# A change to a kernel

A Trainium2 kernel in raw Bass. Each change is traced through the code before it is run; then its result is given, and at the end why.

## The inputs

From the reference program:

~~~python
D_MODEL = 1024
BATCH = 1
SEQ = 256
DEPTH = 2
PLE_DIM = 256
NSA_HEADS = 8
NSA_HEAD_DIM = 64
NSA_GROUPS = 2
NSA_Q_PER_GROUP = NSA_HEADS // NSA_GROUPS
CMP_BLOCK = 32
CMP_STRIDE = 16
CMP_HIDDEN = 4 * NSA_HEAD_DIM
SLC_BLOCK = 64
N_SELECT = 16
WINDOW = 512
Q_BLOCK = 128
RET_HEADS = 4
RET_HEAD_DIM = 128
RET_CHUNK = 128
ROPE_BASE = 10000.0
D_FF = 4 * D_MODEL
EPS = 1e-6
MASK_VALUE = -1e30
FORCE_SCORE = 1e4
NSA_Q_W = NSA_HEADS * NSA_HEAD_DIM
NSA_KV_W = NSA_GROUPS * NSA_HEAD_DIM
NSA_GATE_W = 3 * NSA_HEADS
RET_W = RET_HEADS * RET_HEAD_DIM
IN_SPLITS = (NSA_Q_W, NSA_KV_W, NSA_KV_W, NSA_KV_W, NSA_KV_W, NSA_KV_W, NSA_KV_W, NSA_GATE_W,
             RET_W, RET_W, RET_W, RET_W, D_MODEL, D_MODEL)
D_IN = sum(IN_SPLITS)
HEAD_DIM = 64
MIX_WIDTH = D_MODEL
SB_WIDTH = MIX_WIDTH // 2
SB_HEADS = SB_WIDTH // HEAD_DIM
SSM_WIDTH = MIX_WIDTH - SB_WIDTH
SSM_GROUP = 16
SSM_GROUPS = SSM_WIDTH // SSM_GROUP
SSM_STATE = 64
DSA_HEADS = MIX_WIDTH // HEAD_DIM
def setup_inputs(seed=0):
    out = dict(first_inputs(seed))
    for name, value in second_inputs(seed + 1).items():
        if name != "x":
            out[name + "_2"] = value
    return out
def setup_inputs(seed=0):
    import zlib
    import numpy as np
    out = dict(_drawn_inputs(seed))
    spreads = {}
    factors = {'nsa_q_norm': 3.943,
     'nsa_k_norm': 3.636,
     'cmp_pos_k': 6.391,
     'cmp_pos_v': 2.844,
     'norm_ple': 3.099,
     'ssm_log_dt_2': 45.424,
     'ssm_lam_re_2': 64.0,
     'ssm_lam_im_2': 41.56,
     'ssm_b_re_2': 58.056,
     'ssm_b_im_2': 51.784,
     'ssm_c_re_2': 50.904,
     'ssm_c_im_2': 56.312,
     'ssm_b_glu_2': 53.031}
    for name, (base, spread) in spreads.items():
        noise = np.random.default_rng([zlib.crc32(name.encode()), seed]).standard_normal(out[name].shape)
        drawn = base * np.exp(spread * noise) if base else spread * noise
        out[name] = __import__('jax').numpy.asarray(drawn.astype(out[name].dtype))
    for name, factor in factors.items():
        out[name] = (out[name] * factor).astype(out[name].dtype)
    return out
~~~

## The kernel

This version passes the check below. Parts that the changes do not touch are left out, as marked.

~~~python
from contextlib import ExitStack
import numpy as np
import concourse.bass as bass
from concourse import mybir
F32 = mybir.dt.float32
F32R = mybir.dt.float32r
ALU = mybir.AluOpType
ACT = mybir.ActivationFunctionType
AX_X = mybir.AxisListType.X
P = 128
S = 256
TT = S // P
# ... lines 13 to 17 left out
BANK = 512
# ... lines 19 to 22 left out
HEADS, DH, GROUPS = 8, 64, 2
NCMP, CMP_STRIDE, CMP_LEN, CMP_HID = 16, 16, 32, 256
Z_Q, Z_KC, Z_VC, Z_KS, Z_VS, Z_KW, Z_VW, Z_GATE = 0, 512, 640, 768, 896, 1024, 1152, 1280
# ... lines 26 to 35 left out
IDX_HEADS, IDX_DIM, TOPK = 8, 32, min(256, S // 4)
# ... lines 37 to 52 left out
def constants():
# ... lines 54 to 56 left out
        lo, hi = CONST_AT[name]
# ... lines 58 to 75 left out
    put("cos", np.cos(ang.astype(np.float64)))
    put("sin", np.sin(ang.astype(np.float64)))
    put("own_rows", i[:, None] // 32 == np.arange(4)[None])
    put("suffix", i[:, None] >= i[None, :])
    put("ones", np.ones((P, P)))
    put("strict_keep", i[:, None] < i[None, :])
    put("strict_add", np.where(i[:, None] < i[None, :], 0.0, MASKED))
    put("rel", np.arange(S)[None, :] - P - i[:, None])
    put("fold", i[:, None] % 32 == np.arange(32)[None])
    return c
WIDE = [f"c{c}t{t}" for c in range(5) for t in range(TT)]
WIDE += [f"c{c}t{t}" for c in (5, 6, 7) for t in range(TT)] + ["c8t0", "o0", "c8t1"]
WIDE += [f"c9t{t}" for t in range(TT)] + ["o1", "yr0", "yr1"]
WIDE += [f"c10t{t}" for t in range(TT)] + [f"f{n}" for n in range(FB // 2)] + [f"g{n}" for n in range(4)]
# ... lines 90 to 96 stand in the diff
    order = [f"{pre}ff1.0"]
    for n in range(1, 8):
        order += [f"{pre}ff1.{n}", f"{pre}ff2.{n - 1}"]
# ... lines 100 to 104 left out
def _mlp_names(pre, n, kind):
    return [f"{pre}{kind}{i}" for i in range(n)]
# ... lines 107 to 137 left out
    def __init__(self, sem, per_layer, start=0):
        self.sem, self.per_layer, self.start = sem, per_layer, start
# ... lines 140 to 148 left out
        self.where, self.count, self.last = where, {}, None
    def up(self, signal, by=1):
        self.count[signal] = self.count.get(signal, 0) + by
        self.last = signal
        return signal.sem
    def at(self, signal, n):
        return self.where.value(signal, n)
# ... lines 156 to 160 left out
class Line:
    def __init__(self, banks, names, ready, saved):
        self.banks, self.names, self.ready, self.saved, self.at = banks, names, ready, saved, 0
    def next(self, name):
        assert self.names[self.at] == name, (self.names[self.at], name)
        self.at += 1
        return self.banks[(self.at - 1) % 2], self.at
    def nth_save(self, name):
        return self.names.index(name) + 3
# ... lines 170 to 174 left out
        self.mm, self.tp, self.next_tile, self.tile_done = mm, tp, next_tile, tile_done
# ... lines 176 to 187 left out
def program(nc, ctx, I, out):
# ... lines 189 to 208 left out
    psum = ctx.enter_context(nc.psum_tensor("psum", [P, 8 * BANK], F32))
    bank = [psum[:, b * BANK:(b + 1) * BANK] for b in range(8)]
    scores = psum[:, 4 * BANK:8 * BANK]
# ... lines 212 to 234 left out
    def part(lo, width, pattern=None, **sizes):
        ap = work[:, lo:lo + width]
        return ap.rearrange(pattern, **sizes) if pattern else ap
    qT = part(0, 1024, "p (b t) -> p b t", t=S)
    yaT = qT
# ... lines 240 to 250 left out
    for kind, j0, nj, place in W1_PARTS:
# ... lines 252 to 256 left out
    vz = part(7776, 256, "p (h d) -> p h d", d=DH)
    kcT = part(10784, 64, "p (g n) -> p g n", g=GROUPS)
    qn = part(6240, 1024, "p (t n) -> p t n", t=TT)
    pc = part(6240, 512, "p (t h n) -> p t h n", t=2, n=32)
    pcT = part(6752, 512, "p (b t) -> p b t", t=P)
# ... lines 262 to 267 left out
    ptb = [v.rearrange("p (b t) -> p b t", t=P) for v in (part(4096, 2048), tmp[:, 0:2048], part(4096, 2048))]
# ... lines 269 to 272 left out
    mx, sums, wts = tiny[:, 120:136], tiny[:, 136:152], tiny[:, 152:168]
# ... lines 274 to 316 left out
    BATCHES = [(0, 0, 4), (1, 0, 2), (1, 2, 2)]
    def batch_heads(b):
        _, h0, nh = BATCHES[b]
        return [4 * g + h for g in range(GROUPS) for h in range(h0, h0 + nh)]
    def batch_view(b):
        keys = (BATCHES[b][0] + 1) * P
# ... lines 323 to 329 left out
    def pe_kit(pe, st, wide_, aux_, tiles, splits, places):
        tile = {"at": 0, "owed": 0}
        def mm(o, lhsT, rhs, start, stop, signal=None):
            ins = pe.matmul(o, lhsT, rhs, start=start, stop=stop)
            if signal:
                ins.then_inc(st.up(signal), 1)
            elif tile["owed"]:
                ins.then_inc(st.up(tile_used, tile["owed"]), tile["owed"])
                tile["owed"] = 0
        def tp(o, in_, n=P, signal=None):
            ins = pe.transpose(o, in_, ident[0:n, 0:n])
            if signal:
                ins.then_inc(st.up(signal), 1)
            elif tile["owed"]:
                ins.then_inc(st.up(tile_used, tile["owed"]), tile["owed"])
                tile["owed"] = 0
        def next_tile(name, k, m):
            n = tile["at"]
            assert tiles[n] == name
            pe.wait_ge(tile_in[n % RING].sem, st.at(tile_in[n % RING], 16 * (n // RING + 1)))
            tile["at"] += 1
# ... lines 351 to 353 left out
        def turn_rows(names, source, ready=None, counts=(0, 0)):
# ... lines 355 to 398 left out
        def units_by_tile(line, names, w, col=0):
# ... lines 400 to 413 left out
            lo = w_lo[(tile["at"] - 1) % RING][:, 0:k * m].rearrange("p (k n) -> p k n", k=k)
# ... lines 415 to 438 left out
        def mlp(pre, turns, between=None, second_token=None, between_at=3):
# ... lines 440 to 455 left out
            def turn_hidden():
                for t in range(TT):
                    pe.wait_ge(wide_.saved.sem, st.at(wide_.saved, wide_.nth_save(f"{pre}f{t}")))
# ... lines 459 to 499 left out
            def ff2(n):
# ... lines 501 to 503 left out
                for q in range(4):
                    t, c = divmod(q, 2)
                    for k in range(4):
# ... lines 507 to 509 left out
                        tok, col = slice(t * P, (t + 1) * P), slice(c * BANK, (c + 1) * BANK)
# ... lines 511 to 524 left out
            assert tile["at"] == len(tiles) and not tile["owed"]
        return Kit(mm, tp, next_tile, tile_done, turn_rows, rows_by_tile, units_by_tile, rows_by_split, mlp, finish,
                   turn_token, project, next_split, wait_split, products)
    def pe_layer(pe, st):
        wide_, aux_ = wide.again(WIDE), aux.again(AUX)
        kit = pe_kit(pe, st, wide_, aux_, TILES, SPLITS, PLACES)
        mm, tp, next_tile, tile_done = kit.mm, kit.tp, kit.next_tile, kit.tile_done
        turn_rows, rows_by_tile = kit.turn_rows, kit.rows_by_tile
        def chunk(c, between=None, pieces={}):
            kit.rows_by_split(wide_, [f"c{c}t{t}" for t in range(TT)], f"in{c}", ht_split, (2, 4),
                              min(BANK, D_IN - c * BANK), between, pieces)
        def score_batch(b):
            t, h0, nh = BATCHES[b]
            view, keys = batch_view(b)
            if b:
                pe.wait_ge(exp_ready.sem, st.at(exp_ready, b))
            for n in range(nh):
                for kind in range(2):
                    for g in range(GROUPS):
                        last = n == nh - 1 and kind == g == 1
                        mm(view[:, (g * nh + n) * 2 + kind, :], qT[64 * g:64 * g + 64, h0 + n, t * P:(t + 1) * P],
                           kT[64 * g:64 * g + 64, kind, 0:keys], True, True, scores_ready if last else None)
        def turn_probs(b, n):
            if n == 0:
                pe.wait_ge(probs_ready.sem, st.at(probs_ready, b + 1))
            bk, nth = aux_.next(f"pt{b}.{n}")
            pe.wait_ge(aux_.saved.sem, st.at(aux_.saved, nth))
            for k in range(4):
# ... lines 553 to 572 stand in the diff
            for n, col in enumerate(pair):
                for t in range(TT):
                    tp(b[:, n * S + t * P:n * S + (t + 1) * P], z[:, t, col:col + P],
                       signal=aux_.ready if n == t == 1 else None)
        pe.wait_ge(small_in.sem, st.at(small_in, 16 * 9))
        b, nth = aux_.next("cols")
# ... lines 579 to 582 left out
        for c in range(3):
            chunk(c)
        pe.wait_ge(wide_.saved.sem, st.at(wide_.saved, wide_.nth_save("c1t1")))
        turn_pair("zc", (Z_KC, Z_VC))
        chunk(3)
        pe.wait_ge(aux_.saved.sem, st.at(aux_.saved, aux_.nth_save("zc")))
        pe.wait_ge(w1_in.sem, st.at(w1_in, 16 * len(W1_PARTS)))
        for kind in range(2):
# ... lines 591 to 603 left out
        pe.wait_ge(aux_.saved.sem, st.at(aux_.saved, aux_.nth_save("part1")))
        b, nth = aux_.next("hid")
        pe.wait_ge(aux_.saved.sem, st.at(aux_.saved, nth))
        for n in range(4):
            kind, half = divmod(n, 2)
# ... lines 609 to 611 left out
        pe.wait_ge(aux_.saved.sem, st.at(aux_.saved, aux_.nth_save("k")))
        score_batch(0)
        def compress():
            pe.wait_ge(aux_.saved.sem, st.at(aux_.saved, aux_.nth_save("hid")))
# ... lines 616 to 618 left out
            for kind in range(2):
                for half in range(2):
                    mm(b[:, kind * DH:(kind + 1) * DH], hidT[:, kind, half, :], w2[:, kind, half, :],
                       half == 0, half == 1, aux_.ready if kind == half == 1 else None)
        chunk(5, compress)
        def turn_compressed_key():
            pe.wait_ge(kc_ready.sem, st.at(kc_ready, 1))
            pe.wait_ge(aux_.saved.sem, st.at(aux_.saved, aux_.nth_save("w2")))
            b, nth = aux_.next("kcT")
            pe.wait_ge(aux_.saved.sem, st.at(aux_.saved, nth))
            tp(b[:, 0:P], kcd.rearrange("p u d -> p (u d)"), signal=aux_.ready)
        def compressed_scores(t):
# ... lines 631 to 640 stand in the diff
            pe.wait_ge(aux_.saved.sem, st.at(aux_.saved, nth))
            for n in range(4):
                tp(b[:, n * P:(n + 1) * P], pc[:, n // 2, 4 * (n % 2):4 * (n % 2) + 4, :].rearrange("p h n -> p (h n)"),
# ... lines 644 to 648 left out
        def turn_rotated(n):
            if n == 0:
                pe.wait_ge(rope_ready.sem, st.at(rope_ready, 1))
            a, t = divmod(n, 2)
            b, nth = aux_.next(f"rot{n}")
            pe.wait_ge(aux_.saved.sem, st.at(aux_.saved, nth))
            for h in range(RH):
                lo = (Z_RQ, Z_RK)[a] + h * RD
                tp(b[:, h * P:(h + 1) * P], z[:, t, lo:lo + RD], signal=aux_.ready if h == 3 else None)
        def retention_scores():
            pe.wait_ge(aux_.saved.sem, st.at(aux_.saved, aux_.nth_save("rot3")))
            pe.wait_ge(exp_ready.sem, st.at(exp_ready, 3))
            for h in range(RH):
                o = scores[:, h * BANK:h * BANK + 384]
                mm(o[:, 0:S], qkT[:, 1, h, 0:P], qkT[:, 0, h, :], True, True)
                mm(o[:, S:384], qkT[:, 1, h, P:S], qkT[:, 0, h, P:S], True, True, scores_ready if h == RH - 1 else None)
        def turn_p():
            b, nth = aux_.next("pT")
            pe.wait_ge(aux_.saved.sem, st.at(aux_.saved, nth))
            for k in range(2):
# ... lines 669 to 682 stand in the diff
        chunk(7, None, {(0, 1): lambda: compressed_scores(0), (0, 4): lambda: compressed_scores(1)})
        score_batch(2)
        chunk(8, first_token_values, {(0, 1): turn_compressed_probs, (0, 4): lambda: turn_probs(1, 0),
# ... lines 686 to 690 left out
        chunk(9, retention_scores, pieces)
        o, nth = wide_.next("o1")
# ... lines 693 to 696 left out
        for t in range(TT):
            o, nth = wide_.next(f"yr{t}")
            pe.wait_ge(wide_.saved.sem, st.at(wide_.saved, nth))
            for h in range(RH):
                v = [z[:, m, Z_RV + h * RD:Z_RV + (h + 1) * RD] for m in range(TT)]
                terms = [(inner[:, h, 0:P], v[0])] if t == 0 else [(inner[:, h, P:S], v[0]), (inner[:, h, S:384], v[1])]
                for n, (a, vv) in enumerate(terms):
# ... lines 704 to 711 stand in the diff
                pe.wait_ge(up_saved.sem, st.at(up_saved, first + n - 3))
            for k in range(4):
                if between and k == 2:
                    between()
                mm(scores[:, n * BANK:(n + 1) * BANK], xT[:, k, t * P:(t + 1) * P], w[:, k, c * BANK:(c + 1) * BANK],
                   k == 0, k == 3, up_ready if k == 3 else None)
        def turn_mixed(n):
            t, c = divmod(n, 2)
# ... lines 720 to 722 left out
            for k in range(4):
                lo = (4 * c + k) * P
                tp(b[:, k * P:(k + 1) * P], rows_t[:, t, lo:lo + P], signal=aux_.ready if k == 3 else None)
# ... lines 726 to 737 left out
        pe.wait_ge(aux_.saved.sem, st.at(aux_.saved, aux_.nth_save("yr1")))
# ... lines 739 to 769 left out
    def act_rsqrt(st, act, dst, src, scale, eps, signal=None, power=-0.5):
# ... lines 771 to 777 left out
    def act_norm(st, act, signal=None, power=-0.5, squares=gate_t):
# ... lines 779 to 782 left out
    def act_split(st, act, tiles, splits, name, halves=(0, 1)):
# ... lines 784 to 786 left out
        for h in halves:
            place = places[name][h]
# ... lines 789 to 802 left out
        n, nth = tiles.index(name), splits.index(name)
        signal, _ = lower_digits(name, splits)
# ... lines 805 to 809 left out
    def hidden_pairs(name):
        kind, _, num = name.rpartition(".")
        return (2 * int(num), 2 * int(num) + 1) if kind.endswith("ff1") else ()
    def act_relu(st, act, src, at, tok, signal):
        hi, h = (v[:, at, tok] for v in (hid_hi, hid_f))
        act.activation(h, src, ACT.Relu).then_inc(st.up(signal), 1)
# ... lines 816 to 819 left out
    def act_mlp_by_token(st, act, wide_, pre, tiles, splits):
        def save_rows(t):
            b, nth = wide_.next(f"{pre}f{t}")
            act.wait_ge(wide_.ready.sem, st.at(wide_.ready, nth))
            act.activation(hid_rows[t], b, ACT.Copy).then_inc(st.up(wide_.saved), 1)
# ... lines 825 to 832 left out
    def act_mlp(st, act, wide_, pre, tiles, splits, done=0):
        order = _mlp_tiles(pre)
        for here, ahead in list(zip(order, order[1:]))[done:]:
            if here != f"{pre}ff1.1" or not done:
                act_split(st, act, tiles, splits, ahead)
            for f in hidden_pairs(here):
# ... lines 839 to 842 left out
                act.activation(h, b, ACT.Relu).then_inc(st.up(wide_.saved), 1)
# ... lines 844 to 846 left out
                act.activation(hi, h, ACT.Copy).then_inc(st.up(hid_hi_ready), 1)
# ... lines 848 to 855 left out
    def dve_mlp(st, dve, pre, tiles, splits, done=0):
# ... lines 857 to 865 left out
    def act_layer(act, st):
        wide_, aux_ = wide.again(WIDE), aux.again(AUX)
        def save_half(c, t):
# ... lines 869 to 871 left out
            act.activation(z[:, t, c * BANK:c * BANK + m], b[:, 0:m], ACT.Copy, scale=nrr[:, t:t + 1]).then_inc(st.up(wide_.saved), 1)
# ... lines 873 to 875 left out
        def exps(b):
            nh = len(batch_heads(b))
            view, keys = batch_view(b)
            act.wait_ge(max_ready.sem, st.at(max_ready, b + 1))
            e = rows[:, :].rearrange("p (i n) -> p i n", n=keys)
            for n in range(2 * nh):
                act.activation(e[:, n, :], view[:, n, :], ACT.Exp, bias=mx[:, n:n + 1],
                                     accum_out=sums[:, n:n + 1]) \
                    .then_inc(st.up(exp_ready if n == 2 * nh - 1 else act_step), 1)
# ... lines 885 to 899 left out
        hid, nth = aux_.banks[aux_.names.index("hid") % 2], aux_.names.index("hid") + 1
# ... lines 901 to 904 left out
        act.activation(he, hu, ACT.Sigmoid, scale=2.0 * (2.0 / np.pi) ** 0.5).then_inc(st.up(gelu_gate), 1)
# ... lines 906 to 911 left out
        kv, nth = aux_.banks[aux_.names.index("w2") % 2], aux_.names.index("w2") + 1
        act.wait_ge(aux_.ready.sem, st.at(aux_.ready, nth))
        act.activation(kcs, kv[:, 0:DH], ACT.Square, accum_out=kss).then_inc(st.up(act_step), 1)
# ... lines 915 to 917 left out
        for u in range(2):
            act.activation(kcd[:, u, :], kv[:, 0:DH], ACT.Copy, scale=krr).then_inc(st.up(kc_ready if u else act_step), 1)
# ... lines 920 to 927 left out
            .then_inc(st.up(cmp_exp), 1)
        save_half(7, 1)
        act_split(st, act, TILES, SPLITS, "in9")
# ... lines 931 to 937 stand in the diff
        act.wait_ge(st.last.sem, st.reached())
        act.activation(z[:, :, Z_MA:Z_MB], z[:, :, Z_MA:Z_MB], ACT.Sigmoid).then_inc(st.up(merge_ready), 1)
        save_half(9, 0)
        act.wait_ge(scores_ready.sem, st.at(scores_ready, 4))
        act_split(st, act, TILES, SPLITS, "in10", (0,))
        save_half(9, 1)
# ... lines 944 to 950 stand in the diff
            act.activation(z[:, t, Z_RQ:Z_RQ + 512], b, ACT.Copy).then_inc(st.up(wide_.saved), 1)
        act.wait_ge(st.last.sem, st.reached())
        act.activation(sq[:, :, 0:512], z[:, :, Z_RQ:Z_RQ + 512], ACT.Square).then_inc(st.up(yr_sq), 1)
# ... lines 954 to 967 left out
        for n in range(4):
# ... lines 969 to 971 left out
            act.activation(hi, h, ACT.Copy).then_inc(st.up(ht_high), 1)
# ... lines 973 to 985 left out
    def dve_layer(dve, st):
        wide_, aux_ = wide.again(WIDE), aux.again(AUX)
# ... lines 988 to 991 left out
        def copy(o, a):
            return dve.tensor_copy(o, a)
        def split_turned(names, gain, first=0):
            for n, name in enumerate(names):
# ... lines 996 to 1002 left out
                copy(hi, h).then_inc(st.up(dve_step), 1)
                dve.wait_ge(st.last.sem, st.reached())
                tt(lo, h, hi.bitcast(F32), ALU.subtract).then_inc(st.up(ht_split), 1)
        def maxima(b):
            t, nh = BATCHES[b][0], len(batch_heads(b))
            view, keys = batch_view(b)
            dve.wait_ge(scores_ready.sem, st.at(scores_ready, b + 1))
            diag = view[:, :, t * P:(t + 1) * P]
            tt(diag, diag, bc(K["causal"], 1, 2 * nh), ALU.add).then_inc(st.up(dve_step), 1)
            dve.wait_ge(st.last.sem, st.reached())
            dve.tensor_reduce(mx[:, 0:2 * nh], view, AX_X, ALU.max, negate=True).then_inc(st.up(max_ready), 1)
        def probabilities(b):
            t, h0, per_group = BATCHES[b]
            nh = len(batch_heads(b))
            _, keys = batch_view(b)
            dve.wait_ge(exp_ready.sem, st.at(exp_ready, b + 1))
            dve.reciprocal(wts[:, 0:2 * nh], sums[:, 0:2 * nh]).then_inc(st.up(dve_step), 1)
# ... lines 1020 to 1025 left out
            tt(e, e, bc(wts[:, 0:2 * nh], 2, keys), ALU.mult).then_inc(st.up(probs_ready), 1)
        def save_probs(b, n):
            bk, nth = aux_.next(f"pt{b}.{n}")
            dve.wait_ge(aux_.ready.sem, st.at(aux_.ready, nth))
            copy(ptb[b][:, 4 * n:4 * n + 4, :].rearrange("p b t -> p (b t)"), bk).then_inc(st.up(aux_.saved), 1)
        b, nth = aux_.next("cols")
        dve.wait_ge(aux_.ready.sem, st.at(aux_.ready, nth))
        copy(cols, b[:, 0:64]).then_inc(st.up(aux_.saved), 1)
        dve.wait_ge(st.last.sem, st.reached())
        split_turned([f"n{n}" for n in range(4)], C_MIX)
        for l in range(2):
            copy(cols_turned[64 - 64 * l:128 - 64 * l, :], cols[64 * l:64 * l + 64, :]).then_inc(st.up(dve_step), 1)
        dve.wait_ge(st.last.sem, st.reached())
        b, nth = aux_.next("zc")
# ... lines 1040 to 1064 left out
        for n, (col, r0, nh) in enumerate(((Z_KS, 12, 2), (Z_KW, 16, 2))):
            v = z[:, :, col:col + nh * DH].rearrange("p t (h d) -> p t h d", d=DH)
            tt(v, v, bc(rr[:, :, r0:r0 + nh], 3, DH), ALU.mult).then_inc(st.up(heads_ready if n == 1 else dve_step), 1)
        for kind in range(2):
            b, nth = aux_.next(f"part{kind}")
            dve.wait_ge(aux_.ready.sem, st.at(aux_.ready, nth))
            copy(hidp[:, kind, :], b[:, 0:CMP_HID]).then_inc(st.up(aux_.saved), 1)
        for t in range(TT):
            b, nth = aux_.next(f"q{t}")
            dve.wait_ge(aux_.ready.sem, st.at(aux_.ready, nth))
            tsc(qT[:, :, t * P:(t + 1) * P], b.rearrange("p (k t) -> p k t", t=P), cols[:, C_Q:C_Q + 1], ALU.mult,
                DH ** -0.5, ALU.mult).then_inc(st.up(aux_.saved), 1)
        b, nth = aux_.next("k")
        dve.wait_ge(aux_.ready.sem, st.at(aux_.ready, nth))
        tsc(kT.rearrange("p k t -> p (k t)"), b, cols[:, C_K:C_K + 1], ALU.mult).then_inc(st.up(aux_.saved), 1)
        b, nth = aux_.next("hid")
# ... lines 1081 to 1089 left out
        b, nth = aux_.next("w2")
        dve.wait_ge(kc_ready.sem, st.at(kc_ready, 1))
        tt(vz, bc(b[:, DH:2 * DH], 1, 4), bc(K["own_rows"], 2, DH), ALU.mult).then_inc(st.up(aux_.saved), 1)
        save_probs(0, 0)
        save_probs(0, 1)
        b, nth = aux_.next("kcT")
# ... lines 1096 to 1132 left out
        b, nth = aux_.next("pcT")
        dve.wait_ge(aux_.ready.sem, st.at(aux_.ready, nth))
        copy(pcT.rearrange("p b t -> p (b t)"), b).then_inc(st.up(aux_.saved), 1)
# ... lines 1136 to 1141 left out
        for n in range(4):
            a, t = divmod(n, 2)
            b, nth = aux_.next(f"rot{n}")
            dve.wait_ge(aux_.ready.sem, st.at(aux_.ready, nth))
            copy(qkT[:, a, :, t * P:(t + 1) * P], b.rearrange("p (h t) -> p h t", t=P)).then_inc(st.up(aux_.saved), 1)
        b, nth = aux_.next("pT")
        dve.wait_ge(aux_.ready.sem, st.at(aux_.ready, nth))
        copy(pT.rearrange("p k t -> p (k t)"), b).then_inc(st.up(aux_.saved), 1)
        probabilities(2)
        save_probs(2, 0)
        save_probs(2, 1)
        dve.wait_ge(scores_ready.sem, st.at(scores_ready, 4))
        tt(inner, scores.rearrange("p (h n) -> p h n", n=BANK)[:, :, 0:384],
# ... lines 1155 to 1164 stand in the diff
            .then_inc(st.up(yr_ss), 1)
        dve.wait_ge(silu_ready.sem, st.at(silu_ready, 1))
        sg = tmp[:, 0:1024].rearrange("p (t n) -> p t n", t=TT)
# ... lines 1168 to 1175 left out
        for n in range(4):
            t, c = divmod(n, 2)
# ... lines 1178 to 1180 left out
            if n == 1:
                for t in range(TT):
                    b, nth = aux_.next(f"yr{t}")
                    dve.wait_ge(aux_.ready.sem, st.at(aux_.ready, nth))
                    copy(yrT[:, :, t * P:(t + 1) * P], b.rearrange("p (h t) -> p h t", t=P)).then_inc(st.up(aux_.saved), 1)
# ... lines 1186 to 1194 left out
        def split_mixed(n):
# ... lines 1196 to 1200 left out
            copy(hi, b4).then_inc(st.up(dve_step), 1)
# ... lines 1202 to 1224 left out
        for n in range(4):
# ... lines 1226 to 1228 left out
            tt(xv, xv, scores[:, n * BANK:(n + 1) * BANK], ALU.add).then_inc(st.up(out_saved), 1)
# ... lines 1230 to 1253 left out
        for n in range(4):
            c, t = divmod(n, 2)
            dve.wait_ge(wide_.saved.sem, st.at(wide_.saved, wide_.nth_save(f"g{n}")))
# ... lines 1257 to 1262 left out
    def pool_layer(pool, st):
# ... lines 1264 to 1268 left out
        pool.wait_ge(chunks.saved.sem, st.at(chunks.saved, chunks.nth_save("c4t1")))
        t4 = [tmp[:, n * 512:(n + 1) * 512].rearrange("p (t h d) -> p t h d", t=TT, d=64) for n in range(4)]
        cos, sin = (bc(K[n].rearrange("p (t d) -> p t d", t=TT), 2, RH) for n in ("cos", "sin"))
        for a, col in enumerate((Z_RQ, Z_RK)):
# ... lines 1273 to 1333 left out
    qiT = part(3584, 512, "p (b t) -> p b t", t=S)
    kiz = part(4096, 1024, "p (h t) -> p h t", t=S)
    relu_ = part(5120, 2048)
# ... lines 1337 to 1358 left out
    idx_ready, idx_relu, idx_summed = sig("idx_ready"), sig("idx_relu"), sig("idx_summed")
# ... lines 1360 to 1365 left out
    DSA_GROUPS = [(0, 0, 8), (1, 0, 4), (1, 4, 4), (1, 8, 4), (0, 8, 8), (1, 12, 4)]
# ... lines 1367 to 1371 left out
    def group_scores(g):
        keys = (DSA_GROUPS[g][0] + 1) * P
        return scores[:, 1024 * (g % 2):1024 * (g % 2) + 1024].rearrange("p (i n) -> p i n", n=keys), keys
    def slots(g):
        _, h0, nh = DSA_GROUPS[g]
        return [h0 + 2 * n for n in range(nh // 2)] + [h0 + 2 * n + 1 for n in range(nh // 2)]
    def group_out(g, *tables):
        t, h0, nh = DSA_GROUPS[g]
# ... lines 1380 to 1386 left out
    def sp_tail(sp):
# ... lines 1388 to 1409 left out
        for n, name in enumerate(TILES2):
            sp.wait_ge(tile_used.sem, where.value(tile_used, n + 1))
            kind, _, num = name.rpartition(".")
# ... lines 1413 to 1432 left out
        for n in range(2 * TT):
            t, c = divmod(n, 2)
            col = slice(c * BANK, (c + 1) * BANK)
# ... lines 1436 to 1438 left out
    def pe_tail(pe, st):
        wide_, aux_ = wide.again(WIDE2), aux.again(AUX2)
        kit = pe_kit(pe, st, wide_, aux_, TILES2, SPLITS2, PLACES2)
        mm, tp, next_tile, tile_done = kit.mm, kit.tp, kit.next_tile, kit.tile_done
        def sb_scores(batch):
# ... lines 1444 to 1447 left out
            for hl in range(4):
                blk, r = (4 * batch + hl) // 2, slice(64 * (hl % 2), 64 * (hl % 2) + 64)
# ... lines 1450 to 1512 left out
        b, nth = wide_.next("kk")
# ... lines 1514 to 1532 left out
        b, nth = wide_.next("kk2")
# ... lines 1534 to 1541 left out
        pe.wait_ge(wide_.saved.sem, st.at(wide_.saved, wide_.nth_save("sk1")))
# ... lines 1543 to 1548 left out
        b, nth = wide_.next("sv1")
# ... lines 1550 to 1555 left out
        pe.wait_ge(wide_.saved.sem, st.at(wide_.saved, wide_.nth_save("kk2")))
        pe.wait_ge(ca_placed.sem, st.at(ca_placed, 8))
        ssm_out(0)
        pe.wait_ge(wide_.saved.sem, st.at(wide_.saved, wide_.nth_save("sv1")))
# ... lines 1560 to 1613 left out
        kiw, nth = wide_.next("kiw")
        pe.wait_ge(wide_.saved.sem, st.at(wide_.saved, nth))
        b, nth = wide_.next("qi")
# ... lines 1617 to 1634 left out
        def index_scores(t):
            if t == 0:
                pe.wait_ge(kiz_ready.sem, st.at(kiz_ready, 1))
                pe.wait_ge(wide_.saved.sem, st.at(wide_.saved, wide_.nth_save("qi")))
# ... lines 1639 to 1647 stand in the diff
        kit.units_by_tile(wide_, ["dk"], w)
        b, nth = wide_.next("dv")
        pe.wait_ge(wide_.saved.sem, st.at(wide_.saved, nth))
# ... lines 1651 to 1659 left out
        def dsa_scores(g):
            t, _, _ = DSA_GROUPS[g]
            view, keys = group_scores(g)
            if g < 2:
                pe.wait_ge(idx_relu.sem, st.at(idx_relu, 2))
                pe.wait_ge(wide_.saved.sem, st.at(wide_.saved, wide_.nth_save("dq1")))
            else:
                pe.wait_ge(dsc_read.sem, st.at(dsc_read, g - 1))
            if g > 2:
                pe.wait_ge(wide_.saved.sem, st.at(wide_.saved, wide_.nth_save("dq2" if g == 3 else "dq3")))
# ... lines 1670 to 1685 left out
        def weigh_values(g):
            t, h0, nh = DSA_GROUPS[g]
# ... lines 1688 to 1691 left out
            place = {h: n for n, h in enumerate(slots(g))}
            for hl in range(nh):
                h = h0 + hl
                for kt in range(t + 1):
                    blk = place[h] * (t + 1) + kt
# ... lines 1697 to 1699 left out
        def turn_out(g):
            t, h0, nh = DSA_GROUPS[g]
            o, nth = wide_.next(f"dt{g}")
            pe.wait_ge(wide_.saved.sem, st.at(wide_.saved, max(nth, wide_.nth_save(f"do{g}"))))
# ... lines 1704 to 1706 left out
        def project_out(t, ks, group, between=None):
            pe.wait_ge(wide_.saved.sem, st.at(wide_.saved, wide_.nth_save(f"dt{group}")))
# ... lines 1709 to 1720 left out
        def query_unit(b, blk, signal=None):
# ... lines 1722 to 1724 left out
        b, nth = wide_.next("dq2")
# ... lines 1726 to 1731 left out
        b, nth = wide_.next("dq3")
# ... lines 1733 to 1737 left out
        pe.wait_ge(aux_.saved.sem, st.at(aux_.saved, aux_.nth_save(aux_.names[-1])))
# ... lines 1739 to 1769 left out
    def act_tail(act, st):
        wide_, aux_ = wide.again(WIDE2), aux.again(AUX2)
        norm = [0]
        def save(name, dst, lo=0, hi=BANK, scale=1.0, rows_=slice(0, P), last=True):
# ... lines 1774 to 1798 left out
        def place(dst, src, signal):
# ... lines 1800 to 1826 left out
        act.activation(magtab[:, :, 1:NCH], bc(R[P_M4], 2, NCH - 1), ACT.Copy).then_inc(st.up(mag_placed), 1)
# ... lines 1828 to 1830 left out
        b, nth = wide_.next("kk2")
# ... lines 1832 to 1834 left out
        for w, lo, to, n in shifts:
# ... lines 1836 to 1842 left out
        def softplus_parts(batch):
# ... lines 1844 to 1848 left out
            act.activation(z4, v, ACT.Copy).then_inc(st.up(act_step), 1)
# ... lines 1850 to 1856 left out
        def save_ao(batch):
            b, nth = wide_.next(f"s{'AB'[batch]}")
            act.wait_ge(wide_.ready.sem, st.at(wide_.ready, nth))
            act.activation(ht_hi[:, 2 * batch:2 * batch + 2, :].rearrange("p k t -> p (k t)"), b, ACT.Copy).then_inc(st.up(act_step), 1)
            act.activation(flat(aoT[:, 2 * batch:2 * batch + 2, :]), b, ACT.Copy).then_inc(st.up(wide_.saved), 1)
# ... lines 1862 to 1877 left out
        def y_gate(half):
            act.wait_ge(ygelu_arg.sem, st.at(ygelu_arg, half + 1))
            g = ge[:, half * BANK:(half + 1) * BANK]
            act.activation(g, g, ACT.Sigmoid, scale=2.0 * (2.0 / np.pi) ** 0.5).then_inc(st.up(ygelu_gate), 1)
        def y_place(half):
            act.wait_ge(aux_.saved.sem, st.at(aux_.saved, aux_.nth_save(f"y{half}")))
            for dst, src in y_pieces(half)[0:8]:
                act.activation(dst, src, ACT.Copy).then_inc(st.up(y_placed_act), 1)
# ... lines 1886 to 1894 left out
        for n in range(2):
            b, nth = wide_.next(f"glu{n}")
            act.wait_ge(wide_.ready.sem, st.at(wide_.ready, nth))
            for u in range(2):
                blk = 2 * n + u
# ... lines 1900 to 1912 left out
        b, nth = wide_.next("kiw")
        act.wait_ge(wide_.ready.sem, st.at(wide_.ready, nth))
        act.activation(wiT[32:40, :], b[32:40, 0:S], ACT.Copy, scale=IDX_DIM ** -0.5 * IDX_HEADS ** -0.5) \
            .then_inc(st.up(wi_rows), 1)
        act.wait_ge(kiz_zero.sem, st.at(kiz_zero, 1))
        for hl in range(4):
            act.activation(kiz[32 * hl:32 * hl + 32, hl, :], b[0:32, 0:S], ACT.Copy) \
                .then_inc(st.up(kiz_ready if hl == 3 else act_step), 1)
        q, nth = wide_.next("qi")
        act.wait_ge(wide_.ready.sem, st.at(wide_.ready, nth))
        act.wait_ge(wi_turned.sem, st.at(wi_turned, 1))
        act.activation(wi, bank[2][:, 0:16], ACT.Copy).then_inc(st.up(wide_.saved), 1)
        act.activation(flat(qiT), q, ACT.Copy).then_inc(st.up(wide_.saved), 1)
        def index_relu(t):
            act.wait_ge(idx_ready.sem, st.at(idx_ready, t + 1))
            if t:
                act.wait_ge(idx_summed.sem, st.at(idx_summed, 1))
            n = IDX_HEADS * (t + 1) * P
            act.activation(relu_[:, 0:n], scores[:, 0:n], ACT.Relu).then_inc(st.up(idx_relu), 1)
        index_relu(0)
        b, nth = wide_.next("dk")
        act.wait_ge(wide_.ready.sem, st.at(wide_.ready, nth))
        for f in range(2):
            src = b[64 * f:64 * f + 64, :].rearrange("p (u t) -> p u t", t=S)
            for r in range(2):
                act.activation(dkT[64 * r:64 * r + 64].rearrange("p (u f) t -> p f u t", f=2)[:, f], src, ACT.Copy) \
# ... lines 1939 to 1941 left out
        def save_dq(n):
            save(f"dq{n}", flat(dqT[:, 2 * n:2 * n + 2, :]), scale=DH ** -0.5)
        def dsa_exp(g):
            t, h0, nh = DSA_GROUPS[g]
            act.wait_ge(dmax_ready.sem, st.at(dmax_ready, g + 1))
            e = logit[g].rearrange("p (i n) -> p i n", i=nh)
            for n, h in enumerate(slots(g)):
                act.activation(e[:, n, :], e[:, n, :], ACT.Exp, bias=dmx[:, g, n:n + 1], accum_out=dsums[:, t, h:h + 1]) \
                    .then_inc(st.up(act_step if (n + 1) % (nh // 2) else dexp_ready), 1)
        def save_probs(g):
            act.wait_ge(dpt_ready.sem, st.at(dpt_ready, 2 * g + 2))
            act.activation(prob[g][:, BANK:2 * BANK], bank[3], ACT.Copy).then_inc(st.up(dpt_saved_act), 1)
# ... lines 1954 to 1985 left out
        wide_.at = wide_.names.index("B.f0")
# ... lines 1987 to 1993 left out
    def dve_tail(dve, st):
        wide_, aux_ = wide.again(WIDE2), aux.again(AUX2)
# ... lines 1996 to 2001 left out
        def copy(o, a):
            return dve.tensor_copy(o, a)
# ... lines 2004 to 2010 left out
        def split_turned(names):
            for n, name in enumerate(names):
# ... lines 2013 to 2017 left out
                copy(hi, b4).then_inc(st.up(dve_step), 1)
# ... lines 2019 to 2025 left out
        def add_mixed(t, c):
# ... lines 2027 to 2029 left out
            stt(xv, xv, ALPHA, scores[:, n * BANK:(n + 1) * BANK], ALU.mult, ALU.add).then_inc(st.up(dve_step), 1)
        def add_mlp(first, t, c):
# ... lines 2032 to 2034 left out
            stt(xv, xv, ALPHA, scores[:, n * BANK:(n + 1) * BANK], ALU.mult, ALU.add).then_inc(st.up(ff2_saved), 1)
# ... lines 2036 to 2294 left out
        def top_keys(t):
            keys = (t + 1) * P
# ... lines 2297 to 2324 left out
        def logits(g):
            t, _, nh = DSA_GROUPS[g]
            view, keys = group_scores(g)
# ... lines 2328 to 2341 left out
        def normalise(g):
            t, h0, nh = DSA_GROUPS[g]
# ... lines 2344 to 2399 left out
    def _(sp):
        sp.dma_start(x[:, :, :], I["x"][0].rearrange("(t p) n -> p t n", p=P)).then_inc(x_in.sem, 16)
        sp.dma_start(const[:, :], I["const"]).then_inc(const_in.sem, 16)
        for i in range(DEPTH):
# ... lines 2404 to 2421 left out
            for n, name in enumerate(TILES):
# ... lines 2423 to 2434 left out
                kind, _, num = name.partition(".")
# ... lines 2436 to 2506 left out
    I = {name[3:]: nc.dram_tensor(name, a.shape, mybir.dt.from_np(a.dtype), kind="ExternalInput").ap()
         for name, a in arrays.items()}
# ... lines 2509 to 2511 left out
~~~

## The check

Each version is built for the chip and then run in the instruction-level simulator with its race detector on. The run must end, and the outputs must be finite and agree with the reference within bounds. A version can fail by a data race, a semaphore race, a deadlock, NaN or inf, wrong values, a read of memory that it has not written, or a refusal by the build. The simulator fills memory that was never written with NaN and refuses most reads of bytes that still belong to an earlier tile. The race detector takes semaphore waits and drains, with what follows from them, as order. Queue order serves between TensorE's matmuls and transposes, except in the row-tile case below; on another engine it does not order a compute instruction's write after an earlier compute instruction's read, whatever the distance. It also counts as data races, when nothing orders them, two engines on one PSUM bank and 32-partition quadrant, reads included; two matmuls from different row tiles of one tiling mode into one bank and quadrant; and two Pool instructions in which different Q7 cores both read or both write the same 16 partitions, the cores being counted from each operand's start partition. A wait on an engine's compute instruction covers its earlier compute instructions. Most reads of SBUF or PSUM bytes last written under another tensor's name are refused, padding included.

## Change 1, to the kernel above

~~~diff
--- before.py
+++ after.py
@@ -90,7 +90,7 @@
 AUX = ["cols"] + [f"n{n}" for n in range(4)] + ["zc", "part0", "part1", "q0", "q1", "k", "hid", "w2", "pt0.0", "pt0.1", "kcT",
         "pt0.2", "pt0.3", "cmp0", "cmp1", "pcT"]
 AUX += [f"pt1.{n}" for n in range(4)] + [f"rot{n}" for n in range(4)] + ["pT"] + [f"pt2.{n}" for n in range(4)]
-AUX += ["ya0", "ya1", "yr0", "yr1"] + [f"m{n}" for n in range(4)] + [f"np{n}" for n in range(4)]
+AUX += ["yr0", "yr1"] + [f"m{n}" for n in range(4)] + [f"np{n}" for n in range(4)]
 AUX += [f"ple{n}" for n in range(4)]
 assert len(WIDE) % 2 == 0 and len(AUX) % 2 == 0, (len(WIDE), len(AUX))
 def _mlp_tiles(pre):
@@ -553,20 +553,22 @@
                 lo = (4 * n + k) * P
                 tp(bk[:, k * P:(k + 1) * P], rows[:, lo:lo + P], signal=aux_.ready if k == 3 else None)
         def weigh_values(b, o, last_signal):
-            t = BATCHES[b][0]
-            heads = batch_heads(b)
+            t, h0, nh = BATCHES[b]
             pe.wait_ge(aux_.saved.sem, st.at(aux_.saved, aux_.nth_save(f"pt{b}.3" if b else "pcT")))
-            for place, h in enumerate(heads):
-                g = h // 4
-                terms = [(pcT[:, 2 * t + h // 4, :], vz[:, h % 4, :])]
-                for kind, col in enumerate((Z_VS, Z_VW)):
-                    for kt in range(t + 1):
-                        blk = (place * 2 + kind) * (t + 1) + kt
-                        terms.append((ptb[b][:, blk, :], z[:, kt, col + g * DH:col + (g + 1) * DH]))
-                for n, (a, v) in enumerate(terms):
-                    last = n == len(terms) - 1
-                    mm(o[:, h * DH:(h + 1) * DH], a, v, n == 0, last,
-                       last_signal if last and h == heads[-1] else None)
+            for g in range(GROUPS):
+                for j in range(h0, h0 + nh, 2):
+                    k = (4 * g + j) // 2
+                    out = [o[64 * u:64 * u + 64, k * P:(k + 1) * P] for u in range(2)]
+                    for u in range(2):
+                        mm(out[u], vz[:, j + u, :], pcT[:, 2 * t + g, :], True, False)
+                    for kind, col in enumerate((Z_VS, Z_VW)):
+                        for kt in range(t + 1):
+                            v = z[:, kt, col + g * DH:col + (g + 1) * DH]
+                            last = kind == 1 and kt == t
+                            for u in range(2):
+                                blk = ((g * nh + j - h0 + u) * 2 + kind) * (t + 1) + kt
+                                mm(out[u], v, ptb[b][:, blk, :], False, last,
+                                   last_signal if last and g == u == 1 and j + 2 == h0 + nh else None)
         def turn_pair(name, pair):
             b, nth = aux_.next(name)
             pe.wait_ge(aux_.saved.sem, st.at(aux_.saved, nth))
@@ -631,10 +633,9 @@
             pe.wait_ge(aux_.saved.sem, st.at(aux_.saved, aux_.nth_save("kcT")))
             b, nth = aux_.next(f"cmp{t}")
             pe.wait_ge(aux_.saved.sem, st.at(aux_.saved, nth))
-            for h in range(HEADS):
-                g, hg = divmod(h, 4)
-                mm(b[:, h * 32:h * 32 + 32], qT[:, hg, t * P:(t + 1) * P], kcT[:, g, :], True,
-                   True, aux_.ready if h == HEADS - 1 else None)
+            o = b[:, 0:S].rearrange("p (g h n) -> p h g n", g=GROUPS, n=32)
+            for hg in range(4):
+                mm(o[:, hg], qT[:, hg, t * P:(t + 1) * P], kcT, True, True, aux_.ready if hg == 3 else None)
         def turn_compressed_probs():
             pe.wait_ge(cmp_ready.sem, st.at(cmp_ready, 1))
             b, nth = aux_.next("pcT")
@@ -669,14 +670,6 @@
                 for t in range(TT):
                     tp(b[:, k * S + t * P:k * S + (t + 1) * P], p_sb[:, t, k * P:(k + 1) * P],
                        signal=aux_.ready if k == t == 1 else None)
-        def turn_attended(t):
-            if t == 0:
-                pe.wait_ge(wide_.saved.sem, st.at(wide_.saved, wide_.nth_save("o1")))
-            b, nth = aux_.next(f"ya{t}")
-            pe.wait_ge(aux_.saved.sem, st.at(aux_.saved, nth))
-            for k in range(4):
-                tp(b[:, k * P:(k + 1) * P], z[:, t, Z_Q + k * P:Z_Q + (k + 1) * P],
-                   signal=aux_.ready if k == 3 else None)
         chunk(6, None, {(0, 5): lambda: turn_probs(0, 0), (0, 7): lambda: turn_probs(0, 1), (1, 1): turn_compressed_key,
                         (1, 3): lambda: turn_probs(0, 2), (1, 5): lambda: turn_probs(0, 3)})
         score_batch(1)
@@ -704,8 +697,8 @@
                     last = n == len(terms) - 1
                     mm(o[:, h * RD:(h + 1) * RD], a, vv, n == 0, last,
                        wide_.ready if last and h == RH - 1 else None)
-        chunk(10, None, {(0, 2): lambda: turn_attended(0), (0, 6): lambda: turn_attended(1)})
-        pe.wait_ge(aux_.saved.sem, st.at(aux_.saved, aux_.nth_save("ya1")))
+        chunk(10)
+        pe.wait_ge(wide_.saved.sem, st.at(wide_.saved, wide_.nth_save("o1")))
         def merge(w, xT, n, first, between=None):
             t, c = divmod(n, 2)
             if first:
@@ -931,7 +924,8 @@
         save_half(8, 0)
         b, nth = wide_.next("o0")
         act.wait_ge(wide_.ready.sem, st.at(wide_.ready, nth))
-        act.activation(z[:, 0, Z_Q:Z_Q + 512], b, ACT.Copy).then_inc(st.up(wide_.saved), 1)
+        act.activation(yaT[:, :, 0:P], b.rearrange("p (k t) -> p k t", t=P), ACT.Copy) \
+            .then_inc(st.up(wide_.saved), 1)
         act.wait_ge(aux_.ready.sem, st.at(aux_.ready, aux_.names.index("pt1.3") + 1))
         exps(2)
         save_half(8, 1)
@@ -944,7 +938,8 @@
         act_split(st, act, TILES, SPLITS, "in10", (1,))
         b, nth = wide_.next("o1")
         act.wait_ge(wide_.ready.sem, st.at(wide_.ready, nth))
-        act.activation(z[:, 1, Z_Q:Z_Q + 512], b, ACT.Copy).then_inc(st.up(wide_.saved), 1)
+        act.activation(yaT[:, :, P:S], b.rearrange("p (k t) -> p k t", t=P), ACT.Copy) \
+            .then_inc(st.up(wide_.saved), 1)
         for t in range(TT):
             b, nth = wide_.next(f"yr{t}")
             act.wait_ge(wide_.ready.sem, st.at(wide_.ready, nth))
@@ -1155,10 +1150,6 @@
            K["decay"].rearrange("p (h n) -> p h n", h=RH), ALU.mult).then_inc(st.up(inner_saved), 1)
         save_probs(2, 2)
         save_probs(2, 3)
-        for t in range(TT):
-            b, nth = aux_.next(f"ya{t}")
-            dve.wait_ge(aux_.ready.sem, st.at(aux_.ready, nth))
-            copy(yaT[:, :, t * P:(t + 1) * P], b.rearrange("p (h t) -> p h t", t=P)).then_inc(st.up(aux_.saved), 1)
         dve.wait_ge(yr_sq.sem, st.at(yr_sq, 1))
         dve.tensor_reduce(yss.rearrange("p (t h) -> p t h", t=TT),
                                 sq[:, :, 0:512].rearrange("p t (h d) -> p t h d", d=RD), AX_X, ALU.add) \
@@ -1639,9 +1630,10 @@
             else:
                 pe.wait_ge(idx_relu.sem, st.at(idx_relu, 1))
             keys = (t + 1) * P
-            for h in range(IDX_HEADS):
-                mm(scores[:, h * keys:(h + 1) * keys], qiT[:, h // 4, t * P:(t + 1) * P], kiz[:, h % 4, 0:keys],
-                   True, True, idx_ready if h == IDX_HEADS - 1 else None)
+            for n, h in enumerate((0, 5, 2, 7, 4, 1, 6, 3) if t == 0 else (0, 3, 5, 6, 1, 2, 4, 7)):
+                r = slice(32 * (h % 4), 32 * (h % 4) + 32)
+                mm(scores[:, h * keys:(h + 1) * keys], qiT[r, h // 4, t * P:(t + 1) * P], kiz[r, h % 4, 0:keys],
+                   True, True, idx_ready if n == IDX_HEADS - 1 else None)
         pe.wait_ge(ff2_saved.sem, st.at(ff2_saved, 4))
         index_scores(0)
         w = next_tile("ds2", KT, BANK)
~~~

### Trace

1. The hunks, in order.
 - AUX drops "ya0" and "ya1"; the length falls by two.
 - `weigh_values` swaps operand roles. Its output goes to partition halves of bank `o`, as four blocks of 128 columns.
 - `compressed_scores` issues four matmuls with `kcT` whole (two groups by 32) instead of eight.
 - `turn_attended` is removed.
 - `chunk(10)` loses its pieces, and the wait before the merge becomes `wide_.saved` at `nth_save("o1")`.
 - ACT saves of `o0` and `o1` go to `yaT[:, :, 0:P]` and `yaT[:, :, P:S]`, not to `z`.
 - DVE copies into `yaT` are removed.
 - `index_scores` contracts over 32 rows, `r = slice(32*(h%4), ...)`, of `qiT` and `kiz`, with a new head order, into `scores` (banks 4 to 7).

2. AUX parity. `Line.next` alternates banks by `(at-1) % 2`. Removing two adjacent names keeps the bank of every later name, and the `len(AUX) % 2 == 0` assert still holds. PE loses two `next` calls with two ready increments and DVE loses two `next` calls with two saved increments. The next name on both is "yr0". Its printed consumer uses `nth` from its own `next`. This closes.

3. `weigh_values`, batch 0: t=0, h0=0, nh=4. For g=0, j=0: k=0, and out[0] is partitions 0-63, columns 0-127; out[1] is partitions 64-127. Stationary `vz[:, j+u, :]` is [128, 64], moving `pcT[:, 2*t+g, :]` is [128, 128], giving [64, 128]. The old head h=4g+j+u used `vz[:, h % 4, :]`, which is the same index. For g=1, j=2: k=3, heads 6 and 7.
 The probability block: old `place` for h is g*nh + (h%4 - h0); new is `g * nh + j - h0 + u`. Batch 2 has t=1, h0=2, nh=2: g=1, j=2, u=1 gives place 3 and last blk (3*2+1)*2+1 = 15, the last of 16 blocks. Equal.

4. Do the start flags in `weigh_values` harm each other? u=0 writes quadrants 0 and 1, u=1 writes 2 and 3. The Trainium skill's PSUM page says a first matmul clears the bits of the bank on the written quadrants only, so the u=1 start leaves u=0's bits alone. The next pair's start comes after both groups of the last pair have finished, and data is not cleared. Batch 1 fills k=0 and 2, batch 2 fills k=1 and 3 of `o1`; each group closes before the next in its quadrants. All contract over 128 rows, so these differ only by column tile, and queue order on TensorE serves. The signal is at `last and g == u == 1 and j + 2 == h0 + nh`, the final matmul. This closes.

5. `compressed_scores`. View `o` is `p h g n`; `o[:, hg]` is [128, 2, 32] with columns g*128 + hg*32 + n. The old column was h*32 = (4g+hg)*32, the same. The product uses the same full-partition `qT[:, hg, ...]` with both groups of `kcT`. Each of the four starts clears bits only and overwrites its own columns. The signal is on hg=3. This closes.

6. Is `yaT = qT` overwritten while `qT` is still read? The `o0` save writes token columns 0-127. Their readers, `score_batch(0)` and `compressed_scores(0)`, precede `first_token_values` in the PE stream; the ACT wait on `wide_.ready` covers them. The `o1` save writes columns 128-255, read by `score_batch(1)`, `score_batch(2)` and `compressed_scores(1)`, all issued before `o1`'s matmuls. The write shape is [128, 4, 128] on both sides. Block k holds heads 2k and 2k+1 on partition halves, which is what transposing `z` columns k*P gave. The merge waits for the `o1` save; the wait covers ACT's earlier `o0` save. This closes.

7. `index_scores` values. `kiz[32*hl:32*hl+32, hl, :]` is what ACT fills, and the rest was zeroed (`kiz_zero`). Contracting only rows 32*(h%4) onward therefore gives the same sums. `qiT[r, h // 4, ...]` and `kiz[r, h % 4, ...]` both start at 0, 32, 64 or 96: legal row tiles. The signal moves to n == 7. Values close.

8. `index_scores` banks, t=0, keys=128. Head h writes columns h*128, so heads 0-3 share the first bank of `scores` and heads 4-7 the second. Order, with (row tile, bank): 0 (0, A), 5 (1, B), 2 (2, A), 7 (3, B), 4 (0, B), 1 (1, A), 6 (2, B), 3 (3, A). Every output covers 128 partitions, hence all four quadrants. Is there any order between 0 and 2, row tiles 0 and 2 of bank A? No wait stands inside the loop, and queue order does not serve across row tiles. Heads 7 and 4 are even adjacent: row tiles 3 and 0, both in bank B.

9. t=1, keys=256: two heads per bank. Heads 0 and 1 share a bank with row tiles 0 and 1, heads 2 and 3 with 2 and 3, and so on. The order 0, 3, 5, 6, 1, 2, 4, 7 puts sharers at least three matmuls apart, but without a wait. Same conflict in all four banks.

10. Could spacing excuse this? The Trainium skill's PSUM page quotes the rule that different row tiles may not access one PSUM bank at the same time and that software must synchronise them. It reports an error or silently wrong sums where they did collide. TensorE's page gives in-order matmul completion, but concurrent row tiles start about 4 ns apart, so their writes overlap in time. The check names exactly this pair as a data race. By contrast `score_batch` puts g=0 in the first two banks and g=1 in the last two: batch 0 gives g=1 blocks 8-15, columns 1024 onward; batch 1 gives blocks 4-7 of 256, the same split. There row tiles never share a bank. Before the change, `index_scores` used the full 128-row contraction and had no row tiles.

11. Weighing. Steps 2 to 7 show no fault, and nothing in them stops the run before the tail. Steps 8 and 9 show matmuls of one 32-row tiling mode, from different row tiles, into one bank and quadrant with no wait between. This holds on every schedule, at `index_scores(0)` first. The values themselves would be right if the writes were serialised, so the forecast is a PSUM bank conflict reported by the race detector.

Verdict before the run: it fails with a data race (chance of passing: 7 in 100).

### Result

The version failed with a data race.

~~~text
PsumBankConflict: PSUM bank conflict (core 0): PE WRITE(psum) and the earlier PE WRITE(psum) both use PSUM bank 4, partitions 0-31, and nothing orders them: the earlier instruction is PE instruction #6116 and engine PE is only synchronized with PE instructions through #6115. PSUM collision: two Tensor Engine matmuls from different row tiles (stationary operands at SBUF partitions 0 and 64, tiling mode 32x128) write the same PSUM bank quadrant (partitions 0-127 and 0-127) without ordering. The PE array runs different row tiles of one tiling mode concurrently; on trn2 this is NRT error 1004 (PSUM_COLLISION) at 4 or more fp32 columns per matmul and silently wrong sums at 1-2 columns.
Prior Instruction I-7162 :  PE Matmult wait:S[wide_saved]>=124 out=[dt.float32@psum_set+2048:[[4096, 128], [1, 128]]] in=[dt.float32@work_set+4096:[[10848, 32], [1, 128]], dt.float32@work_set+3584:[[10848, 32], [1, 128]]] start_tensor_calc=True stop_tensor_calc=True tile_size=(32, 128) tile_position=(0, 0) 
Current Instruction I-7164 :  PE Matmult out=[dt.float32@psum_set+2304:[[4096, 128], [1, 128]]] in=[dt.float32@work_set+698880:[[10848, 32], [1, 128]], dt.float32@work_set+697856:[[10848, 32], [1, 128]]] start_tensor_calc=True stop_tensor_calc=True tile_size=(32, 128) tile_position=(64, 0) 
~~~

## Trying a fix

Step 8 found this: bank 4 is its bank A, I-7162 is head 0 (row tile 0, column 2048), I-7164 head 2 (row tile 64, column 2304). A repair must give each row tile its own bank at both t; `index_relu` can restore head order in `relu_`.

~~~diff
--- before.py
+++ after.py
@@ -1631,8 +1631,9 @@
                 pe.wait_ge(idx_relu.sem, st.at(idx_relu, 1))
             keys = (t + 1) * P
-            for n, h in enumerate((0, 5, 2, 7, 4, 1, 6, 3) if t == 0 else (0, 3, 5, 6, 1, 2, 4, 7)):
+            for h in range(IDX_HEADS):
                 r = slice(32 * (h % 4), 32 * (h % 4) + 32)
-                mm(scores[:, h * keys:(h + 1) * keys], qiT[r, h // 4, t * P:(t + 1) * P], kiz[r, h % 4, 0:keys],
-                   True, True, idx_ready if n == IDX_HEADS - 1 else None)
+                lo = (h % 4) * BANK + (h // 4) * keys
+                mm(scores[:, lo:lo + keys], qiT[r, h // 4, t * P:(t + 1) * P], kiz[r, h % 4, 0:keys],
+                   True, True, idx_ready if h == IDX_HEADS - 1 else None)
         pe.wait_ge(ff2_saved.sem, st.at(ff2_saved, 4))
         index_scores(0)
@@ -1920,6 +1921,11 @@
             if t:
                 act.wait_ge(idx_summed.sem, st.at(idx_summed, 1))
-            n = IDX_HEADS * (t + 1) * P
-            act.activation(relu_[:, 0:n], scores[:, 0:n], ACT.Relu).then_inc(st.up(idx_relu), 1)
+            keys = (t + 1) * P
+            by_bank = scores.rearrange("p (r n) -> p r n", n=BANK)
+            for u in range(2):
+                ins = act.activation(relu_[:, 4 * u * keys:4 * (u + 1) * keys].rearrange("p (r n) -> p r n", n=keys),
+                                     by_bank[:, :, u * keys:(u + 1) * keys], ACT.Relu)
+                if u:
+                    ins.then_inc(st.up(idx_relu), 1)
         index_relu(0)
         b, nth = wide_.next("dk")
~~~

Heads h and h + 4 share row tile and bank, so no bank sees two row tiles, and `relu_` keeps its head order. Signal counts stay as they were, and the wait on the second ReLU covers the first. The new risk is that t=0 now uses banks 6 and 7. What covers their last readers before t=0 lies in left-out lines, and `dsa_scores` waits for the second `idx_relu`. A later fault may still be hidden. Chance of passing: 86 in 100.

The patched version passed the check.

The run confirms that one bank per row tile removes the conflict, at t=0 and t=1; the patched version was not run on a chip. The patch cures the fault and adds no wait. A separate bank for each row tile was not the only possible repair, as the try's "must" has it: an ordering wait between row tiles that share a bank would also remove the race. It keeps the 32-row contraction but gives up the mixed head order and the single ReLU instruction, and t=0 now spreads over four banks instead of two. That count 4 of `ff2_saved` covers the last readers of banks 6 and 7 was a guess at left-out lines.

## Why change 1 failed

Queue order between two matmuls does not serve when different row tiles of one tiling mode write one PSUM bank and quadrant. The rule comes from the check, and the Trainium skill's PSUM page says the same. The replaced code contracted over all 128 rows, so it had one row tile and queue order was enough. A chip would be harmed: that page gives error 1004 at 4 or more fp32 columns, and these matmuls write at least 128.

The trace in hindsight. The forecast was right. Step 8 decided it, naming row tiles 0 and 2 in the first bank of `scores`, the very pair reported. The t=1 conflict of step 9 was not reached in the first run, and the patched version does not have it. Step 7 rests on the left-out clearing behind `kiz_zero`, and steps 4 and 6 on the left-out bodies that call `weigh_values`. The patched version keeps the swapped `weigh_values`, the merged `compressed_scores` and the direct `yaT` saves, so the simulator settles the doubts of steps 2 to 7 for its own check, not for a chip.

To carry over. When a matmul's contraction is narrowed to slices that land in different row tiles, map each row tile to its PSUM bank and quadrant for every loop shape. Spacing the matmuls in the queue does not order two row tiles of one tiling mode that share a bank and quadrant; give each row tile its own bank, or put a wait or an explicit drain between them.
